# A change to a kernel

A Trainium2 kernel in Tile. Each change is traced through the code before it is run; then its result is given, and at the end why.

## The inputs

From the reference program:

~~~python
D_MODEL = 1024
BATCH = 1
SEQ = 512
DEPTH = 1
HEAD_DIM = 64
NA_HEADS = 8
NB_HEADS = 8
NB_KV_HEADS = 2
GRID_W = 64
NA_KH_MAX = 8
NA_KW = 16
WIN = 128
BLOCK = 128
ROPE_THETA = 10000.0
D_FF = 2816
EPS = 1e-6
WIDTH_A = NA_HEADS * HEAD_DIM
WIDTH_BQ = NB_HEADS * HEAD_DIM
WIDTH_BKV = NB_KV_HEADS * HEAD_DIM
D_IN = 3 * WIDTH_A + WIDTH_BQ + 2 * WIDTH_BKV + 2 * D_MODEL
SPLITS = (WIDTH_A, 2 * WIDTH_A, 3 * WIDTH_A,
          3 * WIDTH_A + WIDTH_BQ,
          3 * WIDTH_A + WIDTH_BQ + WIDTH_BKV,
          3 * WIDTH_A + WIDTH_BQ + 2 * WIDTH_BKV,
          3 * WIDTH_A + WIDTH_BQ + 2 * WIDTH_BKV + D_MODEL)
DEPTH_2 = 2
N_MIXERS = 2
CONV_K = 4
M_INNER = 2 * D_MODEL
M_HEADS = 4
M_DV = M_INNER // M_HEADS
M_DK = M_DV // 2
M_CHUNK = 64
R_WIDTH = 3 * D_MODEL // 2
R_BLOCKS = 8
R_BS = R_WIDTH // R_BLOCKS
LRU_C = 8.0
N_A = (DEPTH_2 + 1) // 2
N_B = DEPTH_2 // 2
_drawn_inputs = setup_inputs
def setup_inputs(seed=0):
    out = dict(first_inputs(seed))
    for name, value in second_inputs(seed + 1).items():
        if name != "x":
            out[name + "_2"] = value
    return out
def setup_inputs(seed=0):
    import zlib
    import numpy as np
    out = dict(_drawn_inputs(seed))
    spreads = {}
    factors = {'ffn1_norm': 3.975,
     'mix_norm': 8.0,
     'na_rpb': 5.038,
     'sink_logit': 8.0,
     'ffn2_norm': 4.755,
     'm_conv_b_2': 3.162,
     'm_b_i_2': 64.0,
     'm_skip_2': 3.59,
     'r_b_a_2': 55.734,
     'r_b_x_2': 29.102,
     'm_norm_w_2': 3.101}
    for name, (base, spread) in spreads.items():
        noise = np.random.default_rng([zlib.crc32(name.encode()), seed]).standard_normal(out[name].shape)
        drawn = base * np.exp(spread * noise) if base else spread * noise
        out[name] = __import__('jax').numpy.asarray(drawn.astype(out[name].dtype))
    for name, factor in factors.items():
        out[name] = (out[name] * factor).astype(out[name].dtype)
    return out
~~~

## The kernel

This version passes the check below.

~~~python
from contextlib import ExitStack
import concourse.bass as bass
import concourse.tile as tile
from concourse import mybir
from concourse.masks import make_identity
from concourse._compat import with_exitstack
F32 = mybir.dt.float32
F32R = mybir.dt.float32r
AF = mybir.ActivationFunctionType
ALU = mybir.AluOpType
PSUM = bass.MemoryType.PSUM
P = 128
T = 512
D = 1024
KD = D // P
FF = 2816
KF = FF // P
EPS = 1e-6
NEG = -1e30
BIG = 3e38
WU = 1024
VEC = {}
_n = 0
for _name, _w in (
    ("g1", 8), ("gm", 8), ("g2", 8), ("gf", 8), ("l0", 8), ("l1", 8), ("fin", 8),
    ("mcw", 64), ("mcb", 16), ("mnw", 16), ("msk", 16),
    ("rcw", 48), ("rcb", 12), ("rba", 12), ("rbx", 12), ("lam", 12),
    ("sink", 8), ("bi", 1), ("bf", 1),
):
    VEC[_name] = (_n, _w)
    _n += _w
NVEC = _n
@with_exitstack
def kernel_body(ctx: ExitStack, tc: tile.TileContext, a, out):
    nc = tc.nc
    V, S, G, PE = nc.vector, nc.scalar, nc.gpsimd, nc.tensor
    cp = ctx.enter_context(tc.tile_pool(name="cp", bufs=1))
    ap = ctx.enter_context(tc.tile_pool(name="ap", bufs=70))
    vp = ctx.enter_context(tc.tile_pool(name="vp", bufs=5))
    wp = ctx.enter_context(tc.tile_pool(name="wp", bufs=4))
    sp = ctx.enter_context(tc.tile_pool(name="sp", bufs=24))
    dp = ctx.enter_context(tc.tile_pool(name="dp", bufs=4))
    pp = ctx.enter_context(tc.tile_pool(name="pp", bufs=8, space=PSUM))
    def act_tile(dt=F32):
        return ap.tile([P, T], dt, tag="act", name="act")
    def bank():
        return pp.tile([P, T], F32, tag="bank", name="bank")
    def small(n):
        return sp.tile([P, 16], F32, tag="small", name="small")[:, :n]
    def f(t):
        return t.bitcast(F32)
    h = []
    for k in range(KD):
        t = act_tile()
        (S if k % 2 == 0 else G).dma_start(t, a["xT"][k * P : (k + 1) * P, :])
        h.append(t)
    vec = cp.tile([P, NVEC], F32, tag="vec", name="vec")
    G.dma_start(vec, a["vec"])
    def vc(name, i=0, n=None):
        o, w = VEC[name]
        return vec[:, o + i : o + i + (1 if n is None else n)]
    ident = cp.tile([P, P], F32, tag="ident", name="ident")
    make_identity(nc, ident)
    ones = cp.tile([P, T], F32, tag="ones", name="ones")
    V.memset(ones, 1.0)
    mhalf = cp.tile([P, 16], F32, tag="mhalf", name="mhalf")
    G.memset(mhalf, -0.5)
    def wload(src, cols=WU):
        raw = wp.tile([P, WU], F32, tag="raw", name="raw")
        nc.sync.dma_start(raw[:, :cols], src)
        hi = wp.tile([P, WU], F32R, tag="hi", name="hi")
        S.copy(hi[:, :cols], raw[:, :cols])
        lo = wp.tile([P, WU], F32R, tag="lo", name="lo")
        V.tensor_tensor(lo[:, :cols], raw[:, :cols], f(hi[:, :cols]), op=ALU.subtract)
        return hi, lo
    def mm3(ps, st, mv, start, stop):
        PE.matmul(ps, st[0], mv[0], start=start, stop=False)
        PE.matmul(ps, st[0], mv[1], start=False, stop=False)
        PE.matmul(ps, st[1], mv[0], start=False, stop=stop)
    def cut(pair, sl):
        return pair[0][:, sl], pair[1][:, sl]
    def split(x):
        hi = act_tile(F32R)
        S.copy(hi, x)
        lo = act_tile(F32R)
        V.tensor_tensor(lo, x, f(hi), op=ALU.subtract)
        return hi, lo
    def rowcol(t):
        return t.rearrange("p (r c) -> p r c", c=64)
    def colrow(t):
        return t.rearrange("p (c r) -> p r c", r=8)
    def operand(x, gain, perm=False):
        xs = []
        for k in range(KD):
            hi, lo = act_tile(F32R), act_tile(F32R)
            xi, hv, lv = (rowcol(x[k]), colrow(hi), colrow(lo)) if perm else (x[k], hi, lo)
            S.activation(hv, xi, AF.Copy, scale=gain[:, k : k + 1])
            V.scalar_tensor_tensor(lv, xi, gain[:, k : k + 1], f(hv), op0=ALU.mult, op1=ALU.subtract)
            xs.append((hi, lo))
        return xs
    def group(w, xs, ps=None, start=True, stop=True, base=0):
        if ps is None:
            ps = bank()
        n = len(xs)
        for k in range(n):
            c = (base + k) * P
            mm3(ps, cut(w, slice(c, c + P)), xs[k], start and k == 0, stop and k == n - 1)
        return ps
    def stats(x, perm=False):
        acc = None
        for k in range(KD):
            sq = act_tile()
            S.activation(sq, x[k], AF.Square)
            if k == KD - 1 and perm:
                t = act_tile()
                V.tensor_tensor(colrow(t), rowcol(sq), rowcol(acc), op=ALU.add)
                sq = t
            elif k:
                V.tensor_tensor(sq, sq, acc, op=ALU.add)
            acc = sq
        ps = bank()
        for b in range(4):
            PE.matmul(ps[:, b : b + 1], acc[:, b * P : (b + 1) * P], ones[:, :1], start=True, stop=True)
        ms = small(4)
        V.tensor_scalar(ms, ps[:, :4], 1.0 / D, EPS, op0=ALU.mult, op1=ALU.add)
        rs = small(4)
        G.tensor_tensor(rs, ms, mhalf[:, :4], op=ALU.pow)
        return rs, rows(rs)
    def rows(rs):
        ps = bank()
        for b in range(4):
            PE.matmul(ps[:, b * P : (b + 1) * P], rs[:, b : b + 1].to_broadcast([P, P]), ident, start=True, stop=True)
        rb = act_tile()
        V.tensor_copy(rb, ps)
        return rb
    def silu2(ps, rb):
        g = act_tile()
        V.tensor_tensor(g, ps, rb, op=ALU.mult)
        th = act_tile()
        S.activation(th, g, AF.Tanh, scale=0.5)
        s = act_tile()
        V.scalar_tensor_tensor(s, th, 1.0, g, op0=ALU.add, op1=ALU.mult)
        return s
    def ffn(x, gain, gu, dn):
        xs = operand(x, gain)
        _, rb = stats(x)
        pr = []
        for j in range(KF):
            pg = group(wload(gu[2 * j]), xs)
            pu = group(wload(gu[2 * j + 1]), xs)
            s = silu2(pg, rb)
            u = act_tile()
            V.tensor_tensor(u, pu, rb, op=ALU.mult)
            V.tensor_tensor(u, u, s, op=ALU.mult)
            pr.append(split(u))
        for o in range(KD):
            ps = bank()
            for k0 in range(0, KF, 8):
                k1 = min(KF, k0 + 8)
                w = wload(dn[o][:, k0 * P : k1 * P], (k1 - k0) * P)
                group(w, pr[k0:k1], ps, start=k0 == 0, stop=k1 == KF)
            V.scalar_tensor_tensor(x[o], ps, 0.25, x[o], op0=ALU.mult, op1=ALU.add)
    ffn(h, vc("g1", 0, 8), a["gu1"], a["dn1"])
    def mixer(x):
        xs = operand(x, vc("gm", 0, 8), perm=True)
        rs, rb = stats(x, perm=True)
        win = a["win"]
        qc, kc = [], []
        for i in range(4):
            ps = group(wload(win[i]), xs)
            t = act_tile()
            V.scalar_tensor_tensor(t, ps, 0.125, rb, op0=ALU.mult, op1=ALU.mult)
            qc.append(t)
        for i in range(4):
            ps = group(wload(win[4 + i]), xs)
            t = act_tile()
            V.tensor_tensor(t, ps, rb, op=ALU.mult)
            kc.append(t)
        vps = [bank() for _ in range(4)]
        for kk in range(4):
            w = wload(win[8 + kk])
            for b in range(4):
                for j in range(2):
                    k = 2 * kk + j
                    mm3(vps[b], cut(xs[k], slice(b * P, b * P + P)), cut(w, slice(j * T, (j + 1) * T)),
                        k == 0, k == KD - 1)
        va = []
        for b in range(4):
            t = act_tile()
            S.activation(t, vps[b], AF.Copy, scale=rs[:, b : b + 1])
            va.append(t)
        bias = []
        for i in range(6):
            t = act_tile()
            G.dma_start(t, a["bias"][i])
            bias.append(t)
        def softmax(ps, n, e, bt, nm, sm, i, init):
            sx = act_tile()
            V.tensor_tensor_reduce(sx[:, :n], ps, bt, scale=-1.0, scalar=init, op0=ALU.add, op1=ALU.min,
                                   accum_out=nm[:, i : i + 1])
            S.activation(e, sx[:, :n], AF.Exp, bias=nm[:, i : i + 1], scale=-1.0, accum_out=sm[:, i : i + 1])
        def diag(r):
            d = dp.tile([P, P], F32, tag="diag", name="diag")
            G.tensor_scalar(d, ident, r, None, op0=ALU.mult)
            return d
        ya = []
        for i in range(4):
            po = bank()
            for hf in range(2):
                for e in range(2):
                    ro = slice(64 * e, 64 * e + 64)
                    hd = slice((2 * i + e) * 64, (2 * i + e) * 64 + 64)
                    wid = (256, 256) if hf == 0 else (256, 128)
                    tot = sum(wid)
                    ps = bank()
                    for j in range(2):
                        b = 2 * hf + j
                        pj = ps[:, 256 * j : 256 * j + wid[j]]
                        if b < 3:
                            PE.matmul(pj, qc[i][ro, 64 + 128 * b : 192 + 128 * b], kc[i][ro, 128 * b : 128 * b + 256],
                                      start=True, stop=True)
                        else:
                            PE.matmul(pj[0:64], qc[i][ro, 0:64], kc[i][ro, 0:128], start=True, stop=True)
                            PE.matmul(pj[64:128], qc[i][ro, 448:512], kc[i][ro, 384:512], start=True, stop=True)
                    nm, sm, rc = small(2), small(2), small(2)
                    pm = act_tile()
                    for j in range(2):
                        if 2 * hf + j < 3:
                            bt = bias[i][:, e * 256 : e * 256 + 256]
                        else:
                            bt = bias[4 + i // 2][:, (2 * (i % 2) + e) * 128 : (2 * (i % 2) + e) * 128 + 128]
                        c = slice(256 * j, 256 * j + wid[j])
                        softmax(ps[:, c], wid[j], pm[:, c], bt, nm, sm, j, BIG)
                    V.reciprocal(rc, sm)
                    pt = bank()
                    dg = [diag(rc[:, j : j + 1]) for j in range(2)]
                    for c in range(0, tot, P):
                        PE.matmul(pt[:, c : c + P], pm[:, c : c + P], dg[c // 256], start=True, stop=True)
                    ptc = act_tile()
                    S.copy(ptc[:, :tot], pt[:, :tot])
                    for j in range(2):
                        b = 2 * hf + j
                        if b < 3:
                            for kb in range(2):
                                c = 256 * j + kb * P
                                PE.matmul(po[ro, 64 + 128 * b : 192 + 128 * b], va[b + kb][:, hd], ptc[:, c : c + P],
                                          start=kb == 0, stop=kb == 1)
                        else:
                            PE.matmul(po[ro, 0:64], va[0][:, hd], ptc[:, 256:320], start=True, stop=True)
                            PE.matmul(po[ro, 448:512], va[3][:, hd], ptc[:, 320:384], start=True, stop=True)
            ya.append(split(po))
        cos, sin = act_tile(), act_tile()
        G.dma_start(cos, a["rope"][0])
        G.dma_start(sin, a["rope"][1])
        def rope(ps, scale):
            t = act_tile()
            V.scalar_tensor_tensor(rowcol(t), colrow(ps), scale, colrow(rb), op0=ALU.mult, op1=ALU.mult)
            r = act_tile()
            for q in range(4):
                s = q ^ 1
                nc.sync.dma_start(r[32 * q : 32 * q + 32, :], t[32 * s : 32 * s + 32, :])
            V.tensor_tensor(r, r, sin, op=ALU.mult)
            V.tensor_tensor(t, t, cos, op=ALU.mult)
            V.tensor_tensor(t, t, r, op=ALU.add)
            return t
        kb_ = rope(group(wload(win[16]), xs), 1.0)
        qb = [rope(group(wload(win[12 + i]), xs), 0.125) for i in range(4)]
        ps = group(wload(win[17]), xs)
        t = act_tile()
        V.tensor_tensor(rowcol(t), colrow(ps), colrow(rb), op=ALU.mult)
        pv = bank()
        for b in range(4):
            PE.transpose(pv[:, b * P : (b + 1) * P], t[:, b * P : (b + 1) * P], ident)
        vb = act_tile()
        S.copy(vb, pv)
        def gate(i):
            ps = group(wload(win[i]), xs)
            g = act_tile()
            V.tensor_tensor(g, ps, rb, op=ALU.mult)
            S.activation(g, g, AF.Tanh, scale=0.5)
            return g
        ga = [gate(18 + o) for o in range(KD)]
        mask = act_tile()
        V.memset(mask[:, :384], 0.0)
        G.affine_select(mask[:, 0:128], mask[:, 0:128], pattern=[[1, 128]], compare_op=ALU.is_ge, fill=NEG,
                        base=0, channel_multiplier=-1)
        G.affine_select(mask[:, 256:384], mask[:, 256:384], pattern=[[-1, 128]], compare_op=ALU.is_ge, fill=NEG,
                        base=0, channel_multiplier=1)
        nsink = small(8)
        V.tensor_scalar(nsink, vc("sink", 0, 8), -1.0, None, op0=ALU.mult)
        yb = [(act_tile(F32R), act_tile(F32R)) for _ in range(4)]
        for nb in range(4):
            b0, b1 = max(0, nb - 1), min(4, nb + 2)
            n = (b1 - b0) * P
            mo = (b0 - nb + 1) * P
            po = bank()
            for g in range(2):
                ro = slice(64 * g, 64 * g + 64)
                nm, sm = small(4), small(4)
                es = []
                for i in range(4):
                    ps = bank()
                    PE.matmul(ps[:, :n], qb[i][ro, nb * P : nb * P + P], kb_[ro, b0 * P : b1 * P],
                              start=True, stop=True)
                    e = act_tile()
                    softmax(ps[:, :n], n, e[:, :n], mask[:, mo : mo + n], nm, sm, i,
                            nsink[:, 4 * g + i : 4 * g + i + 1])
                    es.append(e)
                rc = small(4)
                V.tensor_tensor(rc, nm, vc("sink", 4 * g, 4), op=ALU.add)
                S.activation(rc, rc, AF.Exp)
                V.tensor_tensor(rc, rc, sm, op=ALU.add)
                V.reciprocal(rc, rc)
                dg = [diag(rc[:, i : i + 1]) for i in range(4)]
                for kb in range(b0, b1):
                    pt = bank()
                    for i in range(4):
                        c = (kb - b0) * P
                        PE.matmul(pt[:, i * P : (i + 1) * P], es[i][:, c : c + P], dg[i], start=True, stop=True)
                    ptc = act_tile()
                    S.copy(ptc, pt)
                    PE.matmul(po[ro, :], vb[:, kb * P + 64 * g : kb * P + 64 * g + 64], ptc,
                              start=kb == b0, stop=kb == b1 - 1)
            for i in range(4):
                hv, lv = (colrow(z)[:, 2 * nb : 2 * nb + 2, :] for z in yb[i])
                pi = rowcol(po)[:, 2 * i : 2 * i + 2, :]
                S.copy(hv, pi)
                V.tensor_tensor(lv, pi, f(hv), op=ALU.subtract)
        gb = [gate(26 + o) for o in range(KD)]
        for br, gt, y in ((a["wba"], ga, ya), (a["wbb"], gb, yb)):
            for o2 in range(4):
                w = wload(br[o2])
                for j in range(2):
                    o = 2 * o2 + j
                    ps = group(w, y, base=4 * j)
                    V.scalar_tensor_tensor(gt[o], gt[o], 1.0, ps, op0=ALU.add, op1=ALU.mult)
        mg = []
        for o in range(KD):
            V.tensor_tensor(ga[o], ga[o], gb[o], op=ALU.add)
            mg.append(split(ga[o]))
        for o in range(KD):
            ps = group(wload(a["wout"][o]), mg)
            V.scalar_tensor_tensor(rowcol(x[o]), colrow(ps), 0.5, rowcol(x[o]), op0=ALU.mult, op1=ALU.add)
    mixer(h)
    ffn(h, vc("g2", 0, 8), a["gu2"], a["dn2"])
    def mlstm(x):
        g0 = small(8)
        V.tensor_tensor(g0, vc("gf", 0, 8), vc("l0", 0, 8), op=ALU.mult)
        xs = operand(x, g0)
        rs1, rb1 = stats(x)
        for k in range(KD):
            V.scalar_tensor_tensor(x[k], x[k], vc("gf", k), rb1, op0=ALU.mult, op1=ALU.mult)
        rs2, rb2 = stats(x)
        rs = small(4)
        V.tensor_tensor(rs, rs1, rs2, op=ALU.mult)
        rsh = small(4)
        V.tensor_scalar(rsh, rs, 0.5, None, op0=ALU.mult)
        rb = act_tile()
        V.tensor_tensor(rb, rb1, rb2, op=ALU.mult)
        nwh = small(16)
        V.tensor_scalar(nwh, vc("mnw", 0, 16), 0.5, None, op0=ALU.mult)
        skq = small(16)
        V.tensor_scalar(skq, vc("msk", 0, 16), 0.25, None, op0=ALU.mult)
        ps = group(wload(a["mif"]), xs)
        R = slice(0, 4)
        def row():
            return act_tile()[R, :]
        it, ft = row(), row()
        V.tensor_tensor(it, ps[0:4, :], rb[0:4, :], op=ALU.mult)
        V.tensor_scalar(it, it, vc("bi")[R], None, op0=ALU.add)
        V.tensor_tensor(ft, ps[32:36, :], rb[32:36, :], op=ALU.mult)
        V.tensor_scalar(ft, ft, vc("bf")[R], None, op0=ALU.add)
        t = row()
        V.scalar_tensor_tensor(t, ft, -1.0, ft, op0=ALU.mult, op1=ALU.max)
        S.activation(t, t, AF.Exp, scale=-1.0)
        l = log1p(t, row)
        V.scalar_tensor_tensor(ft, ft, 0.0, l, op0=ALU.min, op1=ALU.subtract)
        ct = row()
        V.tensor_tensor_scan(ct, ones[R, :], ft, 0.0, op0=ALU.mult, op1=ALU.add)
        gt = row()
        V.tensor_tensor(gt, it, ct, op=ALU.subtract)
        cm = row()
        V.tensor_tensor_scan(cm, ones[R, :], gt, 0.0, op0=ALU.mult, op1=ALU.max)
        mt = row()
        V.tensor_tensor(mt, ct, cm, op=ALU.add)
        ps = bank()
        for b in range(4):
            PE.transpose(ps[:, 4 * b : 4 * b + 4], gt[:, b * P : (b + 1) * P], ident[R, R])
            PE.transpose(ps[:, 16 + 4 * b : 20 + 4 * b], mt[:, b * P : (b + 1) * P], ident[R, R])
        gT = small(16)
        V.tensor_copy(gT, ps[:, 0:16])
        em = small(16)
        S.activation(em, ps[:, 16:32], AF.Exp, scale=-1.0)
        ys = []
        for hd in range(4):
            mh = a["mh"][hd]
            xm, xc2, xcs = [], [], []
            for j in range(4):
                ps = group(wload(mh[j]), xs)
                t = act_tile()
                V.tensor_tensor(t, ps, rb, op=ALU.mult)
                xm.append(split(t))
                c = conv(t, "mcw", 16, "mcb", 4 * hd + j)
                th = act_tile()
                S.activation(th, c, AF.Tanh, scale=0.5)
                V.scalar_tensor_tensor(c, th, 1.0, c, op0=ALU.add, op1=ALU.mult)
                xc2.append(c)
                xcs.append(split(c))
            vps = [bank() for _ in range(4)]
            for kk in range(2):
                w = wload(mh[14 + kk])
                for b in range(4):
                    for j in range(2):
                        k = 2 * kk + j
                        mm3(vps[b], cut(xm[k], slice(b * P, b * P + P)), cut(w, slice(j * T, (j + 1) * T)),
                            k == 0, k == 3)
            vt = []
            for b in range(4):
                t = vp.tile([P, T + 8], F32, tag="v", name="v")
                S.copy(t[:, :T], vps[b])
                G.memset(t[:, T : T + 1], 1.0)
                vt.append(t)
            qk = []
            for i in range(2):
                w = wload(mh[12 + i])
                w3 = tuple(z.rearrange("p (k m) -> p k m", k=4) for z in w)
                for m in range(2):
                    ps = bank()
                    for k in range(4):
                        mm3(ps, tuple(z[:, k, m * P : (m + 1) * P] for z in w3), xcs[k], k == 0, k == 3)
                    t = act_tile()
                    S.activation(t, ps, AF.Copy, scale=(1.0 / 32, 0.5)[i])
                    qk.append(t)
            z2 = []
            for j in range(4):
                z2.append(silu2(group(wload(mh[4 + j]), xs), rb))
            ops = [bank() for _ in range(4)]
            for kk in range(4):
                w = wload(mh[8 + kk])
                for b in range(4):
                    for j in range(2):
                        k = 2 * kk + j
                        mm3(ops[b], cut(xs[k], slice(b * P, b * P + P)), cut(w, slice(j * T, (j + 1) * T)),
                            k == 0, k == KD - 1)
            ot = []
            for b in range(4):
                t = act_tile()
                S.activation(t, ops[b], AF.Tanh, scale=rsh[:, b : b + 1])
                ot.append(t)
            ps = bank()
            PE.matmul(ps, ident[R, hd : hd + 1].to_broadcast([4, P]), cm, start=True, stop=True)
            cb = act_tile()
            V.tensor_copy(cb, ps)
            sm = []
            for s in range(4):
                n = T - s * P
                ps = bank()
                for k in range(2):
                    PE.matmul(ps[:, :n], qk[2 + k][:, s * P : s * P + P], qk[k][:, s * P :], start=k == 0, stop=k == 1)
                e = act_tile()
                V.tensor_scalar(e[:, :n], cb[:, s * P :], gT[:, 4 * s + hd : 4 * s + hd + 1], 0.0,
                                op0=ALU.subtract, op1=ALU.max)
                S.activation(e[:, :n], e[:, :n], AF.Exp, scale=-1.0)
                G.affine_select(e[:, :P], e[:, :P], pattern=[[1, P]], compare_op=ALU.is_ge, fill=0.0,
                                base=0, channel_multiplier=-1)
                V.tensor_tensor(e[:, :n], ps[:, :n], e[:, :n], op=ALU.mult)
                sm.append(e)
            s1, s2, dn, ss = small(4), small(4), small(4), small(4)
            qp = []
            for b in range(4):
                pa, pb = bank(), bank()
                for s in range(b + 1):
                    st = sm[s][:, (b - s) * P : (b - s) * P + P]
                    PE.matmul(pa[:, :256], st, vt[s][:, 0:256], start=s == 0, stop=s == b)
                    PE.matmul(pb[:, :257], st, vt[s][:, 256:513], start=s == 0, stop=s == b)
                V.tensor_copy(dn[:, b : b + 1], pb[:, 256:257])
                t = ot[b]
                V.scalar_tensor_tensor(t[:, :256], t[:, :256], 1.0, pa[:, :256], op0=ALU.add, op1=ALU.mult,
                                       accum_out=s1[:, b : b + 1])
                V.scalar_tensor_tensor(t[:, 256:], t[:, 256:], 1.0, pb[:, :256], op0=ALU.add, op1=ALU.mult,
                                       accum_out=s2[:, b : b + 1])
                qp.append(t)
            V.tensor_tensor(s1, s1, s2, op=ALU.add)
            V.tensor_scalar(s1, s1, -1.0 / T, None, op0=ALU.mult)
            for b in range(4):
                t = act_tile()
                S.activation(t, qp[b], AF.Square, bias=s1[:, b : b + 1], accum_out=ss[:, b : b + 1])
            w_ = small(4)
            V.scalar_tensor_tensor(dn, dn, -1.0, dn, op0=ALU.mult, op1=ALU.max)
            V.tensor_tensor(dn, dn, em.rearrange("p (b h) -> p h b", h=4)[:, hd, :], op=ALU.max)
            V.reciprocal(w_, dn)
            V.tensor_scalar(w_, w_, 0.5, None, op0=ALU.mult)
            V.tensor_tensor(ss, ss, w_, op=ALU.mult)
            V.tensor_tensor(ss, ss, w_, op=ALU.mult)
            V.tensor_scalar(ss, ss, 1.0 / T, EPS, op0=ALU.mult, op1=ALU.add)
            G.tensor_tensor(ss, ss, mhalf[:, :4], op=ALU.pow)
            V.tensor_tensor(w_, w_, ss, op=ALU.mult)
            for b in range(4):
                V.tensor_scalar(qp[b], qp[b], s1[:, b : b + 1], w_[:, b : b + 1], op0=ALU.add, op1=ALU.mult)
            for j in range(4):
                ps = bank()
                for b in range(4):
                    PE.transpose(ps[:, b * P : (b + 1) * P], qp[b][:, j * P : (j + 1) * P], ident)
                i = 4 * hd + j
                S.activation(xc2[j], xc2[j], AF.Copy, scale=skq[:, i : i + 1])
                V.scalar_tensor_tensor(xc2[j], ps, nwh[:, i : i + 1], xc2[j], op0=ALU.mult, op1=ALU.add)
                V.tensor_tensor(xc2[j], xc2[j], z2[j], op=ALU.mult)
                ys.append(split(xc2[j]))
            if hd % 2 == 1:
                for o in range(KD):
                    ps = group(wload(a["mo"][hd // 2][o]), ys)
                    V.tensor_tensor(x[o], ps, x[o], op=ALU.add)
                ys = []
    def log1p(y, mk):
        z = mk()
        V.tensor_scalar(z, y, 2.0, None, op0=ALU.add)
        V.reciprocal(z, z)
        V.tensor_tensor(z, z, y, op=ALU.mult)
        z2 = mk()
        V.tensor_tensor(z2, z, z, op=ALU.mult)
        p = mk()
        V.tensor_scalar(p, z2, 1.0 / 19, None, op0=ALU.mult)
        for d in range(17, 1, -2):
            V.scalar_tensor_tensor(p, p, 1.0 / d, z2, op0=ALU.add, op1=ALU.mult)
        V.scalar_tensor_tensor(p, p, 1.0, z, op0=ALU.add, op1=ALU.mult)
        V.tensor_scalar(p, p, 2.0, None, op0=ALU.mult)
        return p
    def conv(t, w, nt, b, i):
        c = act_tile()
        V.tensor_scalar(c, t, vc(w, 3 * nt + i), vc(b, i), op0=ALU.mult, op1=ALU.add)
        for j in range(2, -1, -1):
            s = 3 - j
            V.scalar_tensor_tensor(c[:, s:], t[:, : T - s], vc(w, j * nt + i), c[:, s:], op0=ALU.mult, op1=ALU.add)
        return c
    mlstm(h)
    def rglru(x):
        xs = operand(x, vc("l1", 0, 8))
        _, rb = stats(x)
        bah, bxh = small(12), small(12)
        V.tensor_scalar(bah, vc("rba", 0, 12), 0.5, None, op0=ALU.mult)
        V.tensor_scalar(bxh, vc("rbx", 0, 12), 0.5, None, op0=ALU.mult)
        lam = vc("lam", 0, 12)
        t = small(12)
        V.scalar_tensor_tensor(t, lam, -1.0, lam, op0=ALU.mult, op1=ALU.max)
        S.activation(t, t, AF.Exp, scale=-1.0)
        l = log1p(t, lambda: small(12))
        spl = small(12)
        V.tensor_scalar(spl, lam, -1.0, 0.0, op0=ALU.mult, op1=ALU.max)
        V.tensor_tensor(spl, spl, l, op=ALU.add)
        sp4, sp2 = small(12), small(12)
        V.tensor_scalar(sp4, spl, -4.0, None, op0=ALU.mult)
        V.tensor_scalar(sp2, spl, 2.0, None, op0=ALU.mult)
        blocks = ((0, 0), (1, 0), (0, 1), (1, 1), (2, 1), (1, 2), (2, 2))
        ys = []
        for p in range(4):
            xc, xcs = [], []
            for j in range(3):
                i = 3 * p + j
                ps = group(wload(a["rxr"][i]), xs)
                t = act_tile()
                V.tensor_tensor(t, ps, rb, op=ALU.mult)
                c = conv(t, "rcw", 12, "rcb", i)
                xc.append(c)
                xcs.append(split(c))
            z2 = [silu2(group(wload(a["rg"][3 * p + j]), xs), rb) for j in range(3)]
            gates = []
            for gi in range(2):
                w = wload(a["rgate"][p][gi], 7 * P)
                pss = []
                for m in range(3):
                    ps = bank()
                    bl = [n for n in range(7) if blocks[n][1] == m]
                    for n in bl:
                        mm3(ps, cut(w, slice(n * P, n * P + P)), xcs[blocks[n][0]], n == bl[0], n == bl[-1])
                    th = act_tile()
                    i = 3 * p + m
                    S.activation(th, ps, AF.Tanh, bias=(bah, bxh)[gi][:, i : i + 1], scale=0.5)
                    pss.append(th)
                gates.append(pss)
            tqs, avs = [], []
            for j in range(3):
                i = 3 * p + j
                av = act_tile()
                S.activation(av, gates[0][j], AF.Exp, bias=sp4[:, i : i + 1], scale=sp4[:, i : i + 1])
                tq = gates[0][j]
                S.activation(tq, gates[0][j], AF.Tanh, bias=sp2[:, i : i + 1], scale=sp2[:, i : i + 1])
                tqs.append(tq)
                avs.append(av)
            for j in range(3):
                S.activation(tqs[j], tqs[j], AF.Sqrt)
            for j in range(3):
                u = gates[1][j]
                V.scalar_tensor_tensor(u, u, 1.0, xc[j], op0=ALU.add, op1=ALU.mult)
                V.scalar_tensor_tensor(tqs[j], avs[j], 1.0, tqs[j], op0=ALU.add, op1=ALU.mult)
                V.tensor_tensor(u, u, tqs[j], op=ALU.mult)
                hs = tqs[j]
                V.tensor_tensor_scan(hs, avs[j], u, 0.0, op0=ALU.mult, op1=ALU.add)
                V.tensor_tensor(hs, hs, z2[j], op=ALU.mult)
                ys.append(split(hs))
            if p % 2 == 1:
                for o in range(KD):
                    ps = group(wload(a["ro"][p // 2][o], 6 * P), ys)
                    V.scalar_tensor_tensor(x[o], ps, 0.25, x[o], op0=ALU.mult, op1=ALU.add)
                ys = []
    rglru(h)
    _, rb = stats(h)
    for k in range(KD):
        t = act_tile()
        V.scalar_tensor_tensor(t, h[k], vc("fin", k), rb, op0=ALU.mult, op1=ALU.mult)
        (nc.sync if k % 2 == 0 else S).dma_start(out[k * P : (k + 1) * P, :], t)
def layouts(inputs):
    import numpy as np
    i = {k: np.asarray(v) for k, v in inputs.items()}
    def kt(w):
        k, m = w.shape
        return np.ascontiguousarray(w.reshape(k // P, P, m).transpose(1, 0, 2)).reshape(P, -1)
    def cols(w):
        return [kt(w[:, c : c + P]) for c in range(0, w.shape[1], P)]
    def kpairs(w):
        return [kt(w[k : k + 2 * P]) for k in range(0, w.shape[0], 2 * P)]
    a = {"xT": np.ascontiguousarray(i["x"][0].T)}
    for n in ("1", "2"):
        g, u = cols(i[f"ffn{n}_w_gate"][0]), cols(i[f"ffn{n}_w_up"][0])
        a["gu" + n] = np.stack([w for p in zip(g, u) for w in p])
        a["dn" + n] = np.stack(cols(i[f"ffn{n}_w_down"][0]))
    w = i["w_in"][0]
    perm = np.concatenate([np.r_[64 * h : 64 * h + 64, 256 + 64 * h : 256 + 64 * h + 64] for h in range(4)])
    a["win"] = np.stack(
        cols(w[:, 0:512]) + cols(w[:, 512:1024]) + kpairs(w[:, 1024:1536])
        + cols(w[:, 1536:2048][:, perm]) + cols(w[:, 2048:2304]) + cols(w[:, 2304:]))
    def two(w):
        c = cols(w)
        return np.stack([np.concatenate(c[j : j + 2], axis=1) for j in range(0, 8, 2)])
    a["wba"] = two(i["w_branch_a"][0])
    a["wbb"] = two(i["w_branch_b"][0][perm])
    a["wout"] = np.stack(cols(i["w_out"][0]))
    rpb = i["na_rpb"][0]
    r = np.arange(8)
    ro = r[None, :] - r[:, None] + 7
    c, y = np.arange(16), np.arange(32)
    co = y[None, :] - c[:, None] + 7
    ok = (y[None, :] >= c[:, None]) & (y[None, :] <= c[:, None] + 15)
    b = rpb[:, ro[None, :, None, :], np.where(ok, co, 0)[:, None, :, None]]
    b = np.where(ok[None, :, None, :, None], b, np.float32(NEG)).reshape(8, P, 256)
    b1 = b.reshape(4, 2, P, 256).transpose(0, 2, 1, 3).reshape(4, P, 512)
    ce, ye = np.r_[0:8, 56:64], np.arange(16)
    co = (np.where(ce < 8, 0, 48)[:, None] + ye[None, :]) - ce[:, None] + 15
    e = rpb[:, ro[None, :, None, :], co[:, None, :, None]].reshape(8, P, P)
    b2 = e.reshape(2, 4, P, P).transpose(0, 2, 1, 3).reshape(2, P, 512)
    a["bias"] = np.concatenate([b1, b2])
    half = 32
    inv = np.float32(10000.0) ** (-np.arange(half, dtype=np.float32) / np.float32(half))
    ang = np.arange(T, dtype=np.float32)[:, None] * inv[None, :].astype(np.float32)
    cos, sin = np.cos(ang).T, np.sin(ang).T
    a["rope"] = np.stack([np.concatenate([cos] * 4), np.concatenate([-sin, sin, -sin, sin])]).astype(np.float32)
    mw = i["m_w_in_2"][0]
    mif = np.zeros((D, P), np.float32)
    mif[:, 0:4] = mw[:, 6144:6148]
    mif[:, 32:36] = mw[:, 6148:6152]
    a["mif"] = kt(mif)
    a["mh"] = np.stack([
        np.stack(
            cols(mw[:, 512 * h : 512 * h + 512]) + cols(mw[:, 2048 + 512 * h : 2560 + 512 * h])
            + kpairs(mw[:, 4096 + 512 * h : 4608 + 512 * h])
            + [kt(i["m_w_q_2"][0, h]), kt(i["m_w_k_2"][0, h])] + kpairs(i["m_w_v_2"][0, h]))
        for h in range(4)])
    mo = i["m_w_out_2"][0]
    a["mo"] = np.stack([np.stack(cols(mo[:1024])), np.stack(cols(mo[1024:]))])
    rw = i["r_w_in_2"][0]
    a["rxr"] = np.stack(cols(rw[:, :1536]))
    a["rg"] = np.stack(cols(rw[:, 1536:]))
    blocks = ((0, 0), (1, 0), (0, 1), (1, 1), (2, 1), (1, 2), (2, 2))
    gt = []
    for p in range(4):
        for n in ("r_w_a_2", "r_w_x_2"):
            m = np.zeros((384, 384), np.float32)
            m[:192, :192] = i[n][0, 2 * p]
            m[192:, 192:] = i[n][0, 2 * p + 1]
            gt.append(np.concatenate([m[k * P : (k + 1) * P, c * P : (c + 1) * P] for k, c in blocks], axis=1))
    a["rgate"] = np.stack(gt).reshape(4, 2, P, 7 * P)
    rwo = i["r_w_out_2"][0]
    a["ro"] = np.stack([np.stack(cols(rwo[:768])), np.stack(cols(rwo[768:]))])
    def pv(v):
        return v.reshape(-1, P).T
    def head4(v):
        o = np.zeros((P, 1), np.float32)
        o[:4, 0] = v
        return o
    parts = {
        "g1": pv(i["ffn1_norm"][0]), "gm": pv(i["mix_norm"][0]), "g2": pv(i["ffn2_norm"][0]),
        "gf": pv(i["final_norm"]), "l0": pv(i["ln_g_2"][0]), "l1": pv(i["ln_g_2"][1]), "fin": pv(i["final_g_2"]),
        "mcw": np.concatenate([pv(i["m_conv_w_2"][0, j]) for j in range(4)], axis=1),
        "mcb": pv(i["m_conv_b_2"][0]), "mnw": pv(i["m_norm_w_2"][0]), "msk": pv(i["m_skip_2"][0]),
        "rcw": np.concatenate([pv(i["r_conv_w_2"][0, j]) for j in range(4)], axis=1),
        "rcb": pv(i["r_conv_b_2"][0]), "rba": pv(i["r_b_a_2"][0]), "rbx": pv(i["r_b_x_2"][0]),
        "lam": pv(i["r_lam_2"][0]), "sink": np.tile(i["sink_logit"][0][None, :], (P, 1)),
        "bi": head4(i["m_b_i_2"][0]), "bf": head4(i["m_b_f_2"][0]),
    }
    a["vec"] = np.concatenate([parts[n] for n in VEC], axis=1)
    return {k: np.ascontiguousarray(v) for k, v in a.items()}
def kernel(**inputs):
    import numpy as np
    import concourse.bacc as bacc
    from concourse.bass_utils import run_bass_kernel_spmd
    nc = bacc.Bacc("TRN2", target_bir_lowering=False, num_devices=1)
    lay = layouts(inputs)
    arrays = {f"in_{k}_dram": v for k, v in lay.items()}
    args = {
        k: nc.dram_tensor(f"in_{k}_dram", v.shape, mybir.dt.from_np(v.dtype), kind="ExternalInput").ap()
        for k, v in lay.items()
    }
    out = nc.dram_tensor("out_0_dram", (D, T), F32, kind="ExternalOutput").ap()
    with tile.TileContext(nc) as tc:
        kernel_body(tc, args, out)
    r = run_bass_kernel_spmd(nc, [arrays], core_ids=[0])
    got = r.results[0]["out_0_dram"]
    return np.ascontiguousarray(got.T)[None]
~~~

## The check

Each version is built for the chip and then run in the instruction-level simulator with its race detector on. The run must end, and the outputs must be finite and agree with the reference within bounds. A version can fail by a data race, a semaphore race, a deadlock, NaN or inf, wrong values, a read of memory that it has not written, or a refusal by the build. The simulator fills memory that was never written with NaN and refuses most reads of bytes that still belong to an earlier tile. Tile gives a tile its slot at its first write; tiles of one tag take their slots in the order in which the code first writes them, while other ready work may be reordered; a deadlock over slots is found when the kernel is built.

## Change 1, to the kernel above

~~~diff
--- before.py
+++ after.py
@@ -35,27 +35,34 @@
     nc = tc.nc
     V, S, G, PE = nc.vector, nc.scalar, nc.gpsimd, nc.tensor
     cp = ctx.enter_context(tc.tile_pool(name="cp", bufs=1))
-    ap = ctx.enter_context(tc.tile_pool(name="ap", bufs=70))
+    ap = ctx.enter_context(tc.tile_pool(name="ap", bufs=50))
     vp = ctx.enter_context(tc.tile_pool(name="vp", bufs=5))
     wp = ctx.enter_context(tc.tile_pool(name="wp", bufs=4))
     sp = ctx.enter_context(tc.tile_pool(name="sp", bufs=24))
     dp = ctx.enter_context(tc.tile_pool(name="dp", bufs=4))
-    pp = ctx.enter_context(tc.tile_pool(name="pp", bufs=8, space=PSUM))
+    rp = ctx.enter_context(tc.tile_pool(name="rp", bufs=2))
+    xp = ctx.enter_context(tc.tile_pool(name="xp", bufs=18))
+    pp = ctx.enter_context(tc.tile_pool(name="pp", bufs=4, space=PSUM))
+    qp = ctx.enter_context(tc.tile_pool(name="qp", bufs=4, space=PSUM))
     def act_tile(dt=F32):
         return ap.tile([P, T], dt, tag="act", name="act")
     def bank():
         return pp.tile([P, T], F32, tag="bank", name="bank")
+    def ctile(dt=F32):
+        return xp.tile([P, T], dt, tag="chain", name="chain")
+    def cbank():
+        return qp.tile([P, T], F32, tag="cbank", name="cbank")
     def small(n):
         return sp.tile([P, 16], F32, tag="small", name="small")[:, :n]
     def f(t):
         return t.bitcast(F32)
+    vec = cp.tile([P, NVEC], F32, tag="vec", name="vec")
+    S.dma_start(vec, a["vec"])
     h = []
     for k in range(KD):
         t = act_tile()
-        (S if k % 2 == 0 else G).dma_start(t, a["xT"][k * P : (k + 1) * P, :])
+        S.dma_start(t, a["xT"][k * P : (k + 1) * P, :])
         h.append(t)
-    vec = cp.tile([P, NVEC], F32, tag="vec", name="vec")
-    G.dma_start(vec, a["vec"])
     def vc(name, i=0, n=None):
         o, w = VEC[name]
         return vec[:, o + i : o + i + (1 if n is None else n)]
@@ -79,10 +86,10 @@
         PE.matmul(ps, st[1], mv[0], start=False, stop=stop)
     def cut(pair, sl):
         return pair[0][:, sl], pair[1][:, sl]
-    def split(x):
-        hi = act_tile(F32R)
+    def split(x, mk=act_tile):
+        hi = mk(F32R)
         S.copy(hi, x)
-        lo = act_tile(F32R)
+        lo = mk(F32R)
         V.tensor_tensor(lo, x, f(hi), op=ALU.subtract)
         return hi, lo
     def rowcol(t):
@@ -106,33 +113,37 @@
             c = (base + k) * P
             mm3(ps, cut(w, slice(c, c + P)), xs[k], start and k == 0, stop and k == n - 1)
         return ps
-    def stats(x, perm=False):
+    def sumsq(x, perm=False, gain=None):
         acc = None
         for k in range(KD):
-            sq = act_tile()
-            S.activation(sq, x[k], AF.Square)
+            sq = ctile()
+            S.activation(sq, x[k], AF.Square, scale=1.0 if gain is None else gain[:, k : k + 1])
             if k == KD - 1 and perm:
-                t = act_tile()
+                t = ctile()
                 V.tensor_tensor(colrow(t), rowcol(sq), rowcol(acc), op=ALU.add)
                 sq = t
             elif k:
                 V.tensor_tensor(sq, sq, acc, op=ALU.add)
             acc = sq
-        ps = bank()
+        ps = cbank()
         for b in range(4):
             PE.matmul(ps[:, b : b + 1], acc[:, b * P : (b + 1) * P], ones[:, :1], start=True, stop=True)
-        ms = small(4)
-        V.tensor_scalar(ms, ps[:, :4], 1.0 / D, EPS, op0=ALU.mult, op1=ALU.add)
+        return ps[:, :4]
+    def rstd(ms):
         rs = small(4)
-        G.tensor_tensor(rs, ms, mhalf[:, :4], op=ALU.pow)
-        return rs, rows(rs)
+        V.tensor_scalar(rs, ms, 1.0 / D, EPS, op0=ALU.mult, op1=ALU.add)
+        G.tensor_tensor(rs, rs, mhalf[:, :4], op=ALU.pow)
+        return rs
     def rows(rs):
-        ps = bank()
+        ps = cbank()
         for b in range(4):
             PE.matmul(ps[:, b * P : (b + 1) * P], rs[:, b : b + 1].to_broadcast([P, P]), ident, start=True, stop=True)
-        rb = act_tile()
+        rb = rp.tile([P, T], F32, tag="rb", name="rb")
         V.tensor_copy(rb, ps)
         return rb
+    def stats(x, perm=False):
+        rs = rstd(sumsq(x, perm))
+        return rs, rows(rs)
     def silu2(ps, rb):
         g = act_tile()
         V.tensor_tensor(g, ps, rb, op=ALU.mult)
@@ -144,22 +155,21 @@
     def ffn(x, gain, gu, dn):
         xs = operand(x, gain)
         _, rb = stats(x)
-        pr = []
-        for j in range(KF):
-            pg = group(wload(gu[2 * j]), xs)
-            pu = group(wload(gu[2 * j + 1]), xs)
-            s = silu2(pg, rb)
-            u = act_tile()
-            V.tensor_tensor(u, pu, rb, op=ALU.mult)
-            V.tensor_tensor(u, u, s, op=ALU.mult)
-            pr.append(split(u))
-        for o in range(KD):
-            ps = bank()
-            for k0 in range(0, KF, 8):
-                k1 = min(KF, k0 + 8)
+        for k0 in range(0, KF, 8):
+            k1 = min(KF, k0 + 8)
+            pr = []
+            for j in range(k0, k1):
+                pg = group(wload(gu[2 * j]), xs)
+                pu = group(wload(gu[2 * j + 1]), xs)
+                s = silu2(pg, rb)
+                u = act_tile()
+                V.tensor_tensor(u, pu, rb, op=ALU.mult)
+                V.tensor_tensor(u, u, s, op=ALU.mult)
+                pr.append(split(u))
+            for o in range(KD):
                 w = wload(dn[o][:, k0 * P : k1 * P], (k1 - k0) * P)
-                group(w, pr[k0:k1], ps, start=k0 == 0, stop=k1 == KF)
-            V.scalar_tensor_tensor(x[o], ps, 0.25, x[o], op0=ALU.mult, op1=ALU.add)
+                ps = group(w, pr)
+                V.scalar_tensor_tensor(x[o], ps, 0.25, x[o], op0=ALU.mult, op1=ALU.add)
     ffn(h, vc("g1", 0, 8), a["gu1"], a["dn1"])
     def mixer(x):
         xs = operand(x, vc("gm", 0, 8), perm=True)
@@ -195,7 +205,7 @@
             G.dma_start(t, a["bias"][i])
             bias.append(t)
         def softmax(ps, n, e, bt, nm, sm, i, init):
-            sx = act_tile()
+            sx = ctile()
             V.tensor_tensor_reduce(sx[:, :n], ps, bt, scale=-1.0, scalar=init, op0=ALU.add, op1=ALU.min,
                                    accum_out=nm[:, i : i + 1])
             S.activation(e, sx[:, :n], AF.Exp, bias=nm[:, i : i + 1], scale=-1.0, accum_out=sm[:, i : i + 1])
@@ -205,14 +215,14 @@
             return d
         ya = []
         for i in range(4):
-            po = bank()
+            po = cbank()
             for hf in range(2):
                 for e in range(2):
                     ro = slice(64 * e, 64 * e + 64)
                     hd = slice((2 * i + e) * 64, (2 * i + e) * 64 + 64)
                     wid = (256, 256) if hf == 0 else (256, 128)
                     tot = sum(wid)
-                    ps = bank()
+                    ps = cbank()
                     for j in range(2):
                         b = 2 * hf + j
                         pj = ps[:, 256 * j : 256 * j + wid[j]]
@@ -223,7 +233,7 @@
                             PE.matmul(pj[0:64], qc[i][ro, 0:64], kc[i][ro, 0:128], start=True, stop=True)
                             PE.matmul(pj[64:128], qc[i][ro, 448:512], kc[i][ro, 384:512], start=True, stop=True)
                     nm, sm, rc = small(2), small(2), small(2)
-                    pm = act_tile()
+                    pm = ctile()
                     for j in range(2):
                         if 2 * hf + j < 3:
                             bt = bias[i][:, e * 256 : e * 256 + 256]
@@ -232,11 +242,11 @@
                         c = slice(256 * j, 256 * j + wid[j])
                         softmax(ps[:, c], wid[j], pm[:, c], bt, nm, sm, j, BIG)
                     V.reciprocal(rc, sm)
-                    pt = bank()
+                    pt = cbank()
                     dg = [diag(rc[:, j : j + 1]) for j in range(2)]
                     for c in range(0, tot, P):
                         PE.matmul(pt[:, c : c + P], pm[:, c : c + P], dg[c // 256], start=True, stop=True)
-                    ptc = act_tile()
+                    ptc = ctile()
                     S.copy(ptc[:, :tot], pt[:, :tot])
                     for j in range(2):
                         b = 2 * hf + j
@@ -248,7 +258,7 @@
                         else:
                             PE.matmul(po[ro, 0:64], va[0][:, hd], ptc[:, 256:320], start=True, stop=True)
                             PE.matmul(po[ro, 448:512], va[3][:, hd], ptc[:, 320:384], start=True, stop=True)
-            ya.append(split(po))
+            ya.append(split(po, ctile))
         cos, sin = act_tile(), act_tile()
         G.dma_start(cos, a["rope"][0])
         G.dma_start(sin, a["rope"][1])
@@ -280,7 +290,7 @@
             S.activation(g, g, AF.Tanh, scale=0.5)
             return g
         ga = [gate(18 + o) for o in range(KD)]
-        mask = act_tile()
+        mask = ctile()
         V.memset(mask[:, :384], 0.0)
         G.affine_select(mask[:, 0:128], mask[:, 0:128], pattern=[[1, 128]], compare_op=ALU.is_ge, fill=NEG,
                         base=0, channel_multiplier=-1)
@@ -293,16 +303,16 @@
             b0, b1 = max(0, nb - 1), min(4, nb + 2)
             n = (b1 - b0) * P
             mo = (b0 - nb + 1) * P
-            po = bank()
+            po = cbank()
             for g in range(2):
                 ro = slice(64 * g, 64 * g + 64)
                 nm, sm = small(4), small(4)
                 es = []
                 for i in range(4):
-                    ps = bank()
+                    ps = cbank()
                     PE.matmul(ps[:, :n], qb[i][ro, nb * P : nb * P + P], kb_[ro, b0 * P : b1 * P],
                               start=True, stop=True)
-                    e = act_tile()
+                    e = ctile()
                     softmax(ps[:, :n], n, e[:, :n], mask[:, mo : mo + n], nm, sm, i,
                             nsink[:, 4 * g + i : 4 * g + i + 1])
                     es.append(e)
@@ -313,11 +323,11 @@
                 V.reciprocal(rc, rc)
                 dg = [diag(rc[:, i : i + 1]) for i in range(4)]
                 for kb in range(b0, b1):
-                    pt = bank()
+                    pt = cbank()
                     for i in range(4):
                         c = (kb - b0) * P
                         PE.matmul(pt[:, i * P : (i + 1) * P], es[i][:, c : c + P], dg[i], start=True, stop=True)
-                    ptc = act_tile()
+                    ptc = ctile()
                     S.copy(ptc, pt)
                     PE.matmul(po[ro, :], vb[:, kb * P + 64 * g : kb * P + 64 * g + 64], ptc,
                               start=kb == b0, stop=kb == b1 - 1)
@@ -347,16 +357,20 @@
         g0 = small(8)
         V.tensor_tensor(g0, vc("gf", 0, 8), vc("l0", 0, 8), op=ALU.mult)
         xs = operand(x, g0)
-        rs1, rb1 = stats(x)
+        s1 = sumsq(x)
+        s2 = sumsq(x, gain=vc("gf", 0, 8))
+        rs1 = rstd(s1)
+        ms = small(4)
+        V.tensor_tensor(ms, rs1, rs1, op=ALU.mult)
+        V.tensor_tensor(ms, ms, s2, op=ALU.mult)
+        rs = rstd(ms)
+        V.tensor_tensor(rs, rs, rs1, op=ALU.mult)
+        rsh = small(4)
+        V.tensor_scalar(rsh, rs, 0.5, None, op0=ALU.mult)
+        rb = rows(rs)
+        rb1 = rows(rs1)
         for k in range(KD):
             V.scalar_tensor_tensor(x[k], x[k], vc("gf", k), rb1, op0=ALU.mult, op1=ALU.mult)
-        rs2, rb2 = stats(x)
-        rs = small(4)
-        V.tensor_tensor(rs, rs1, rs2, op=ALU.mult)
-        rsh = small(4)
-        V.tensor_scalar(rsh, rs, 0.5, None, op0=ALU.mult)
-        rb = act_tile()
-        V.tensor_tensor(rb, rb1, rb2, op=ALU.mult)
         nwh = small(16)
         V.tensor_scalar(nwh, vc("mnw", 0, 16), 0.5, None, op0=ALU.mult)
         skq = small(16)
@@ -364,7 +378,7 @@
         ps = group(wload(a["mif"]), xs)
         R = slice(0, 4)
         def row():
-            return act_tile()[R, :]
+            return ctile()[R, :]
         it, ft = row(), row()
         V.tensor_tensor(it, ps[0:4, :], rb[0:4, :], op=ALU.mult)
         V.tensor_scalar(it, it, vc("bi")[R], None, op0=ALU.add)
@@ -383,7 +397,7 @@
         V.tensor_tensor_scan(cm, ones[R, :], gt, 0.0, op0=ALU.mult, op1=ALU.max)
         mt = row()
         V.tensor_tensor(mt, ct, cm, op=ALU.add)
-        ps = bank()
+        ps = cbank()
         for b in range(4):
             PE.transpose(ps[:, 4 * b : 4 * b + 4], gt[:, b * P : (b + 1) * P], ident[R, R])
             PE.transpose(ps[:, 16 + 4 * b : 20 + 4 * b], mt[:, b * P : (b + 1) * P], ident[R, R])
@@ -447,17 +461,17 @@
                 t = act_tile()
                 S.activation(t, ops[b], AF.Tanh, scale=rsh[:, b : b + 1])
                 ot.append(t)
-            ps = bank()
+            ps = cbank()
             PE.matmul(ps, ident[R, hd : hd + 1].to_broadcast([4, P]), cm, start=True, stop=True)
-            cb = act_tile()
+            cb = ctile()
             V.tensor_copy(cb, ps)
             sm = []
             for s in range(4):
                 n = T - s * P
-                ps = bank()
+                ps = cbank()
                 for k in range(2):
                     PE.matmul(ps[:, :n], qk[2 + k][:, s * P : s * P + P], qk[k][:, s * P :], start=k == 0, stop=k == 1)
-                e = act_tile()
+                e = ctile()
                 V.tensor_scalar(e[:, :n], cb[:, s * P :], gT[:, 4 * s + hd : 4 * s + hd + 1], 0.0,
                                 op0=ALU.subtract, op1=ALU.max)
                 S.activation(e[:, :n], e[:, :n], AF.Exp, scale=-1.0)
@@ -468,7 +482,7 @@
             s1, s2, dn, ss = small(4), small(4), small(4), small(4)
             qp = []
             for b in range(4):
-                pa, pb = bank(), bank()
+                pa, pb = cbank(), cbank()
                 for s in range(b + 1):
                     st = sm[s][:, (b - s) * P : (b - s) * P + P]
                     PE.matmul(pa[:, :256], st, vt[s][:, 0:256], start=s == 0, stop=s == b)
@@ -483,7 +497,7 @@
             V.tensor_tensor(s1, s1, s2, op=ALU.add)
             V.tensor_scalar(s1, s1, -1.0 / T, None, op0=ALU.mult)
             for b in range(4):
-                t = act_tile()
+                t = ctile()
                 S.activation(t, qp[b], AF.Square, bias=s1[:, b : b + 1], accum_out=ss[:, b : b + 1])
             w_ = small(4)
             V.scalar_tensor_tensor(dn, dn, -1.0, dn, op0=ALU.mult, op1=ALU.max)
@@ -498,19 +512,21 @@
             for b in range(4):
                 V.tensor_scalar(qp[b], qp[b], s1[:, b : b + 1], w_[:, b : b + 1], op0=ALU.add, op1=ALU.mult)
             for j in range(4):
-                ps = bank()
+                ps = cbank()
                 for b in range(4):
                     PE.transpose(ps[:, b * P : (b + 1) * P], qp[b][:, j * P : (j + 1) * P], ident)
                 i = 4 * hd + j
                 S.activation(xc2[j], xc2[j], AF.Copy, scale=skq[:, i : i + 1])
                 V.scalar_tensor_tensor(xc2[j], ps, nwh[:, i : i + 1], xc2[j], op0=ALU.mult, op1=ALU.add)
                 V.tensor_tensor(xc2[j], xc2[j], z2[j], op=ALU.mult)
-                ys.append(split(xc2[j]))
-            if hd % 2 == 1:
-                for o in range(KD):
-                    ps = group(wload(a["mo"][hd // 2][o]), ys)
+                ys.append(split(xc2[j], ctile))
+            for o2 in range(4):
+                w = wload(a["mo"][hd][o2])
+                for j in range(2):
+                    ps = group(w, ys, base=4 * j)
+                    o = 2 * o2 + j
                     V.tensor_tensor(x[o], ps, x[o], op=ALU.add)
-                ys = []
+            ys = []
     def log1p(y, mk):
         z = mk()
         V.tensor_scalar(z, y, 2.0, None, op0=ALU.add)
@@ -665,7 +681,7 @@
             + [kt(i["m_w_q_2"][0, h]), kt(i["m_w_k_2"][0, h])] + kpairs(i["m_w_v_2"][0, h]))
         for h in range(4)])
     mo = i["m_w_out_2"][0]
-    a["mo"] = np.stack([np.stack(cols(mo[:1024])), np.stack(cols(mo[1024:]))])
+    a["mo"] = np.stack([two(mo[512 * h : 512 * h + 512]) for h in range(4)])
     rw = i["r_w_in_2"][0]
     a["rxr"] = np.stack(cols(rw[:, :1536]))
     a["rg"] = np.stack(cols(rw[:, 1536:]))
~~~

### Trace

1. Hunks in order.
   - Pools: `ap` goes from 70 to 50, new `rp` has 2, new `xp` has 18, `pp` goes from 8 to 4, new `qp` (PSUM) has 4. `ctile`/`cbank` are added.
   - Loads: the `vec` DMA moves first, and all x loads go on `S`.
   - `split` gains `mk`.
   - `stats` is divided into `sumsq`, `rstd` and `rows`; `rb` comes from `rp`.
   - `ffn` is chunked as 8, 8, 6, with x updated per chunk.
   - `mixer`: `sx`, `pm`, `ptc`, `e`, `mask` and `ya` move to tag "chain"; `po`, `ps`, `pt` move to "cbank".
   - `mlstm`: both sums are taken before x is rescaled; rows, `cb`, `sm`, square scratch and `ys` move to "chain"; output projection is per head.
   - `layouts`: `mo` has a new shape.

2. Space. `ap` loses 20 × 2048 = 40960 bytes per partition. `xp` adds 18 × 2048 = 36864 and `rp` adds 2 × 2048 = 4096, together 40960, so SBUF use is unchanged. PSUM is 4 + 4 = 8 tiles of 512 fp32, one 2 KiB bank each, and the Trainium skill's PSUM page gives 8 banks per partition. It fits exactly.

3. Names. `cbank` closes over `qp`, and `mlstm` runs `qp = []`. Does that replace the pool? The assignment is inside `def mlstm`, so it is a local there, and `cbank` reads the variable of `kernel_body`. The default `mk=act_tile` is evaluated after `act_tile` is defined. `vec` exists before any `vc` call.

4. Method for slots. A tile holds its slot from first write to last access, and tags are served in code order. If code order never needs more live tiles than `bufs`, the earliest pending instruction can always proceed. The counts below are therefore taken in code order.

5. Act tag in `ffn`: h 8 and xs 16 give 24. At the eighth j, `pr` holds 14, giving 38. Then `g`, `th`, `s` give 41, `u` at most 42, and the split pair at most 44. After the chunk, 40 remain, and `pr` is dropped after its eight output groups. The last chunk has 6 pairs. 44 ≤ 50.

6. Act tag in `mixer`, first half: 24 + `qc` 4 + `kc` 4 + `va` 4 + `bias` 6 = 42. `ya` no longer counts here. After the loop those 18 are dead and 24 remain; `cos`, `sin`, five rope outputs and their temporaries fit easily.

7. Act tag in `mixer`, second half: 24 + `kb_`/`qb` 5 + `vb` 1 + `ga` 8 = 38; `yb` is first written at nb=0 and adds 8, giving 46. At `gb`, the keys and queries are dead: 24 + `ga` 8 + `yb` 8 + `gb` 8 = 48. Then xs and `yb` die, and h 8 + `ga` 8 + `gb` 8 + `mg` 16 = 40. The peak is 48, under 50.

8. Act tag in `mlstm`: 24, then at the last j of a head xm 8, xc2 4, xcs 8 give 44; with `t` or `th` alive it is at most 45. The V projection releases xm, leaving 36. The first three `qk` tiles bring 39, and xcs dies before the fourth, leaving 32. `z2` gives 36 plus two temporaries, and `ot` gives 40. It fits.

9. Act tag in `rglru`, second p of a pair: 24 + ys 6 + xc 3 + xcs 6 + z2 3 = 42. The six gate outputs make 48. Does the next `av` overflow? Its three tiles come after the last gate matmul, which frees xcs: 42 + 3 = 45. The first final split adds 2, giving 47. The peak is 48 ≤ 50.

10. Chain tag. `sumsq` needs 2, or 3 with perm. Attention A: ya up to 8, with `sx`, `pm`, `ptc` on top, at most 11. Attention B: ya 8 + mask 1 + es 4 + `sx` 1 = 14; with `ptc` it stays below 18. `mlstm` rows: `it`, `ft`, `t`, `z`, `z2`, `p` are six, later fewer; `cm` stays for all heads. Per head: cm 1 + cb 1 + sm 4, then `ys` 8 with cm gives 9. `ys` is consumed within the head. Nothing reaches 18.

11. PSUM tags. "bank": `vps` and `ops` take four each; their predecessors `pg`, `pu`, q/k outputs are evacuated before them in code order, and `wload` needs no bank. Four suffice. "cbank": attention A and attention B each hold `po` and one of `ps`/`pt`; `mlstm` holds `s1` and `s2` together, two, both read before `rows`; `pa`, `pb` are two. All are within 4. Matmul accumulation groups still each own their bank. The four column matmuls in `sumsq` are each complete groups on disjoint columns; a later start clears bits, not data, and none accumulates afterwards.

12. `rb` tag. `mlstm` writes `rb = rows(rs)` then `rb1 = rows(rs1)`. Does a third `rows` call evict the long-lived `rb`? `rb1` is last read in the x update and no further `rows` runs in `mlstm`. The earlier `mixer` and `ffn` each hold one. Two slots suffice.

13. Statistics algebra. The old second sum was over y = x·gf·rs1. The new `s2` is the sum of (gf·x)², since ACTIVATE applies the scale before the function (the Trainium skill, "ScalarE: Activation LUTs"). `ms` = rs1²·s2, and `rstd(ms)` divides by D, adds EPS and takes the power −0.5, giving rs2. `rs` times rs1 equals the old product. Both sums read x before the `scalar_tensor_tensor` over x[k], so the unscaled x is what they see. The three g-dependent names agree: xs uses gf·l0 on unscaled x, and `rb` = rows(rs) matches.

14. Operand legality. `V.tensor_tensor(ms, ms, s2)` has one PSUM input and one SBUF input, within the PSUM page's limit of one tensor input from PSUM for VectorE. `G.tensor_tensor(rs, rs, mhalf)` touches only SBUF; in-place elementwise with equal patterns reads each element before writing it. The `scale` of Square is a [P,1] slice of `vec`. `split(…, ctile)` still writes F32R through `hi` and `lo`.

15. `ffn` arithmetic. For k0=16, k1=22, `dn[o][:, 2048:2816]` has 768 columns; `group` over six pairs reads columns 0 to 767 of the loaded tile. Each chunk adds 0.25·ps to x[o]. xs and `rb` were computed before x changed and are not recomputed, so three partial sums equal the old single one up to rounding.

16. `mo` layout. `two(mo[512h:512h+512])`: each `cols` entry is [128, 4·128], two joined give [128, 1024], four per head. `wload(a["mo"][hd][o2])` loads 1024 columns. `group(w, ys, base=4*j)` reads blocks 4j to 4j+3, that is output o = 2·o2+j over the head's four k-tiles. `ys` has exactly four pairs and resets each head. Rows 512h onward match index 4·hd+j. `two` is defined earlier in `layouts`.

17. Load order. x tiles and `vec` are on the ACT queue, and readers wait on their DMA through Tile's tracking. Nothing rests on queue order.

18. Weighing. The riskiest change is the `ap` cut, whose peak is 48 of 50 in `mixer` at `gb` and in `rglru` at the gates; `ya.append(split(po, ctile))` and the release of xcs before `av = act_tile()` close it. The reworked norm and the `mo` layout agree with their readers. No fault was found, so the forecast is a pass.

Verdict before the run: it passes the check (chance of passing: 93 in 100).

### Result

The version passed the check.

## Why change 1 passed

A near version deadlocked:

~~~text
DeadlockException: Deadlock detected!
Tile hi_4700 (needed by I-4701, InstTensorCopy from kernel.py::79) is waiting for a slot of tag 'hi' (without tag= or offset=, a tile's tag is its name) of pool 'wp' (bufs=4); all of that tag's slots are held by hi_4564, hi_4598, hi_4632, hi_4666.
Tile raw_4834 (needed by I-4835, InstDMACopy from kernel.py::77) is waiting for a slot of tag 'raw' (without tag= or offset=, a tile's tag is its name) of pool 'wp' (bufs=4); all of that tag's slots are held by raw_4698, raw_4732, raw_4766, raw_4800.
[cut]
~~~

From that version to this one:

~~~diff
--- before.py
+++ after.py
@@ -291,5 +291,5 @@
             return g
         ga = [gate(18 + o) for o in range(KD)]
-        mask = act_tile()
+        mask = ctile()
         V.memset(mask[:, :384], 0.0)
         G.affine_select(mask[:, 0:128], mask[:, 0:128], pattern=[[1, 128]], compare_op=ALU.is_ge, fill=NEG,
@@ -304,5 +304,5 @@
             n = (b1 - b0) * P
             mo = (b0 - nb + 1) * P
-            po = bank()
+            po = cbank()
             for g in range(2):
                 ro = slice(64 * g, 64 * g + 64)
@@ -310,8 +310,8 @@
                 es = []
                 for i in range(4):
-                    ps = bank()
+                    ps = cbank()
                     PE.matmul(ps[:, :n], qb[i][ro, nb * P : nb * P + P], kb_[ro, b0 * P : b1 * P],
                               start=True, stop=True)
-                    e = act_tile()
+                    e = ctile()
                     softmax(ps[:, :n], n, e[:, :n], mask[:, mo : mo + n], nm, sm, i,
                             nsink[:, 4 * g + i : 4 * g + i + 1])
@@ -324,9 +324,9 @@
                 dg = [diag(rc[:, i : i + 1]) for i in range(4)]
                 for kb in range(b0, b1):
-                    pt = bank()
+                    pt = cbank()
                     for i in range(4):
                         c = (kb - b0) * P
                         PE.matmul(pt[:, i * P : (i + 1) * P], es[i][:, c : c + P], dg[i], start=True, stop=True)
-                    ptc = act_tile()
+                    ptc = ctile()
                     S.copy(ptc, pt)
                     PE.matmul(po[ro, :], vb[:, kb * P + 64 * g : kb * P + 64 * g + 64], ptc,
~~~

The place that decides it is the second attention in `mixer`, under the cut to `bufs=50`. Tag "act" there holds h 8, xs 16 (still needed by `gb`), `kb_` and `qb` 5, `vb` 1 and `ga` 8, which is 38. From the end of nb=0, `yb` adds 8, giving 46. The scratch stays out of that tag through `mask = ctile()`, `e = ctile()` and `ptc = ctile()`. In tag "chain" the peak is ya 8, mask 1, es 4 and `sx` 1, or 14 of 18.

The near version kept those three in "act". At nb=1 it holds 46 + mask 1 = 47. Three `e` tiles make 50, and the fourth has no slot. The first three cannot be released, because the reciprocal and `dg` wait for all four sums and the `pt` matmuls come after them. The message shows tags 'hi' and 'raw' of `wp` all held. That is likely the queue of weight loads for the later `gb` gates, backed up behind the stalled attention. The printed part does not name "act". The rule comes from the stated slot order and the code: a tile holds its slot until its last access. With 70 slots, the starting kernel had room here.

On a chip. No chip run of this version is shown, and a pass in the simulator leaves that open.

The trace in hindsight. The forecast was right. Steps 7 and 10 decided it: 46 act tiles in attention B and 14 chain tiles both recount correctly. The two peaks of 48 do not.

Step 7 is false in "h 8 + `ga` 8 + `gb` 8 + `mg` 16 = 40": `ga[o]` and `gb[o]` end as each pair is written, so the peak is 25. Its 48 at `gb` is also one too high: the last readers of xs are the matmuls before the eighth `g` is written, so the peak is at the seventh, 24 + 8 + 8 + 7 = 47. Step 18 repeats the 48.

Step 9 is false in "The six gate outputs make 48": the last gate matmuls read `xcs` before the sixth `th` is written, and `xcs[0]` ends before the fifth, so the peak is 42 + 4 = 46 at the fourth. It is also false in "adds 2, giving 47": `xc[0]`, `u`, `avs[0]` and `z2[0]` are already dead, so 45 − 4 + 2 = 43.

Step 10 is false in "are six": `t` is last read before `z2` is written, so the rows peak at five.

Step 11 is false in "Matmul accumulation groups still each own their bank": in attention A several groups share the bank of `po`. They lie on disjoint columns or in different quadrants, and each is closed before the next starts, as in the kernel before the change.

The wrong counts are all too high, and none of these errors changes the outcome. Step 18 ranked `ya` and `xcs` as the closers and left out `e = ctile()`. The pass settles the slot, norm and `mo` doubts for the simulator.

To carry over. When a pool is cut and scratch moves to another tag, count the long-lived tiles of the old tag at the second trip of a loop that also fills a lasting output such as `yb`, then add every tile that must be live together, such as all four `e`.
